# A change to a kernel

A Trainium2 kernel in Tile for eight cores. Each change is traced through the code before it is run; then its result is given, and at the end why.

## The inputs

From the reference program:

~~~python
D_MODEL = 1024
BATCH = 1
SEQ = 512
DEPTH = 2
N_MIXERS = 2
N_HEADS = 16
HEAD_DIM = D_MODEL // N_HEADS
ATTN_WIDTH = N_HEADS * HEAD_DIM
Q_BLOCK = 128
POOL_WINDOWS = (2, 4, 8, 16)
N_POOL_GROUPS = len(POOL_WINDOWS)
POOL_GROUP_DIM = D_MODEL // N_POOL_GROUPS
D_FF = ((8 * D_MODEL // 3 + 255) // 256) * 256
N_ATTN_LAYERS = (DEPTH + 1) // 2
N_POOL_LAYERS = DEPTH // 2
EPS = 1e-6
kernel_name = "stickbreak_pool_interleaved_trunk"
_drawn_inputs = setup_float32
def setup_float32(seed: int = 0) -> dict:
    key = jax.random.key(0)
    ks = jax.random.split(key, 12)
    f32 = jnp.float32
    x = jax.random.normal(ks[0], (BATCH, SEQ, D_MODEL), f32)
    mix_norm = 1.0 + 0.02 * jax.random.normal(ks[1], (DEPTH, D_MODEL), f32)
    ffn_norm = 1.0 + 0.02 * jax.random.normal(ks[2], (DEPTH, D_MODEL), f32)
    attn_w_qkv = jax.random.normal(ks[3], (N_ATTN_LAYERS, D_MODEL, 3 * ATTN_WIDTH), f32) * D_MODEL ** -0.5
    attn_q_norm = 1.0 + 0.02 * jax.random.normal(ks[4], (N_ATTN_LAYERS, HEAD_DIM), f32)
    attn_k_norm = 1.0 + 0.02 * jax.random.normal(ks[5], (N_ATTN_LAYERS, HEAD_DIM), f32)
    attn_w_o = jax.random.normal(ks[6], (N_ATTN_LAYERS, ATTN_WIDTH, D_MODEL), f32) * ATTN_WIDTH ** -0.5
    pool_w = jax.random.normal(ks[7], (N_POOL_LAYERS, N_POOL_GROUPS, POOL_GROUP_DIM, POOL_GROUP_DIM), f32) * POOL_GROUP_DIM ** -0.5
    pool_scale = 1.0 + 0.02 * jax.random.normal(ks[8], (N_POOL_LAYERS, D_MODEL), f32)
    ffn_w_gu = jax.random.normal(ks[9], (DEPTH, D_MODEL, 2 * D_FF), f32) * D_MODEL ** -0.5
    ffn_w_down = jax.random.normal(ks[10], (DEPTH, D_FF, D_MODEL), f32) * D_FF ** -0.5
    return {"x": x, "mix_norm": mix_norm, "ffn_norm": ffn_norm,
            "attn_w_qkv": attn_w_qkv, "attn_q_norm": attn_q_norm, "attn_k_norm": attn_k_norm,
            "attn_w_o": attn_w_o, "pool_w": pool_w, "pool_scale": pool_scale,
            "ffn_w_gu": ffn_w_gu, "ffn_w_down": ffn_w_down}
def setup_float32(seed=0):
    import zlib
    import numpy as np
    out = dict(_drawn_inputs(seed))
    spreads = {}
    factors = {'mix_norm': 2.856,
     'ffn_norm': 3.239,
     'attn_q_norm': 8.0,
     'attn_k_norm': 8.0,
     'pool_scale': 5.133}
    for name, (base, spread) in spreads.items():
        noise = np.random.default_rng([zlib.crc32(name.encode()), seed]).standard_normal(out[name].shape)
        drawn = base * np.exp(spread * noise) if base else spread * noise
        out[name] = __import__('jax').numpy.asarray(drawn.astype(out[name].dtype))
    for name, factor in factors.items():
        out[name] = (out[name] * factor).astype(out[name].dtype)
    return out
def setup_inputs():
    return {k: jnp.asarray(v).astype(jnp.bfloat16) for k, v in setup_float32(0).items()}
~~~

## The kernel

This version passes the check below. Parts that the changes do not touch are left out, as marked.

~~~python
import numpy as np
import ml_dtypes
from concourse import mybir, bass
BF = mybir.dt.bfloat16
F16 = mybir.dt.float16
F32 = mybir.dt.float32
ALU = mybir.AluOpType
AF = mybir.ActivationFunctionType
GROUPS = [list(range(8))]
P = 128
D = 1024
S = 512
NC_ = 8
H = 2
T = S // H
OWN = T // NC_
HALO = 16
NB = OWN // 16 + 1
FF = 2816
FC = FF // NC_
FT = [(0, 128), (128, 128), (256, 96)]
EPS = 1e-6
I32 = mybir.dt.int32
RSQRT_MAGIC = 0x5F3759DF
RS_LEAD = -5.0 / 16.0
WINDOWS = (2, 4, 8, 16)
PIECES = [(0, 512), (512, 768), (768, 1024)]
def input_shard_spec():
    core = ("core_a", "core_b", "hbm")
    return {
        "attn_w_o": (None, core, None),
        "ffn_w_down": (None, core, None),
    }
def _bf_consts():
    ident = np.eye(128, dtype=np.float32)
    k = np.arange(128)
    upper = (k[:, None] > k[None, :]).astype(np.float32)
    block = ((k[:, None] // 64) == (k[None, :] // 64)).astype(np.float32) / 64.0
    masks = [(k[:, None] < (64 * h + np.arange(64))[None, :]).astype(np.float32) for h in range(2)]
    sel = (k[:, None] % 16 == np.arange(16)[None, :]).astype(np.float32)
    sel32 = []
    for b in range(2):
        m = np.zeros((128, 32), np.float32)
        m[:, 16 * b:16 * b + 16] = sel
        sel32.append(m)
    return np.concatenate([ident, upper, block, *masks, sel, *sel32], axis=1)
def _core_tables():
    out = np.zeros((NC_, NB * 16, H * 4 * OWN + 1), np.float32)
    for c in range(NC_):
        for h in range(H):
            t = h * T + c * OWN + np.arange(OWN)
            k = h * T + c * OWN - HALO + np.arange(NB * 16)
            for g, w in enumerate(WINDOWS):
                d = t[None, :] - k[:, None]
                m = ((d >= 0) & (d < w)) / np.minimum(t + 1, w)[None, :] - (d == 0)
                out[c, :, (h * 4 + g) * OWN:(h * 4 + g + 1) * OWN] = RS_LEAD * m
        out[c, :, -1] = 0.0 if c == 0 else 1.0
    return out.reshape(NC_ * NB * 16, -1)
def kernel(tc, ins, outs):
    nc = tc.nc
    x = ins["x"]
    cst_np = _bf_consts()
    W = cst_np.shape[1]
    cst_d = nc.inline_tensor(cst_np.astype(ml_dtypes.bfloat16), name="cst_bf")
    tab_np = _core_tables()
    TW = tab_np.shape[1]
# ... lines 67 to 69 left out
    ENG = mybir.EngineType
    with (
        tc.sbuf_pool(name="sb", bufs=1) as sb,
        tc.sbuf_pool(name="wk", bufs=2) as wk,
        tc.psum_pool(name="ps", bufs=1) as ps,
        tc.manual_schedule(engines={ENG.PE, ENG.Activation, ENG.DVE}),
    ):
        x_sb = wk.tile([P, 4, D], BF, name="x_sb", tag="big")
        def load_x(b):
            nc.sync.dma_start(out=x_sb[:, b, :], in_=x[0, b * 128:(b + 1) * 128, :])
        load_x(0)
        load_x(1)
        cst = sb.tile([P, W], BF, name="cst")
        nc.scalar.dma_start(out=cst[:, 0:128], in_=cst_d[:, 0:128])
        ident = cst[:, 0:128]
        upper = cst[:, 128:256]
        blk64 = cst[:, 256:384]
        msk = [cst[:, 384 + 64 * h:448 + 64 * h] for h in range(2)]
        sel = cst[:, 512:528]
        sel32 = [cst[:, 528 + 32 * b:560 + 32 * b] for b in range(2)]
        prm = sb.tile([44, P], BF, name="prm")
        nc.scalar.dma_start(out=prm[0:16, :], in_=ins["mix_norm"][:, :].rearrange("l (c p) -> (l c) p", p=P))
        nc.scalar.dma_start(out=prm[16:32, :], in_=ins["ffn_norm"][:, :].rearrange("l (c p) -> (l c) p", p=P))
        for r, name in ((32, "attn_q_norm"), (33, "attn_k_norm")):
            nc.gpsimd.dma_start(out=prm[r:r + 1, :].rearrange("o (i d) -> o i d", i=2), in_=ins[name][:, :].unsqueeze(1).broadcast_to([1, 2, 64]))
        nc.scalar.preload_act_table_set("natural_log_exp_and_others")
        wraw = wk.tile([P, 8, 384], BF, name="wraw", tag="big")
        wqkv = sb.tile([P, 8, 384], F16, name="wqkv")
        wsrc = ins["attn_w_qkv"][0].rearrange("(c p) e -> p c e", p=P)
        for i in range(3):
            nc.sync.dma_start(out=wraw[:, :, i * 128:(i + 1) * 128], in_=wsrc[:, :, bass.ds(pid * 128 + i * 1024, 128)])
            if i == 0:
                load_x(2)
                load_x(3)
            if i == 1:
                nc.sync.dma_start(out=cst[:, 128:W], in_=cst_d[:, 128:W])
        xres = [sb.tile([NB * 16, D], BF, name=f"xres{h}") for h in range(H)]
        tab = sb.tile([NB * 16, TW], F32, name="tab")
        nc.sync.dma_start(out=tab[:], in_=tab_d[bass.ds(pid * (NB * 16), NB * 16), :])
        wo = sb.tile([P, D], BF, name="wo")
        nc.sync.dma_start(out=wo[:], in_=ins["attn_w_o"][0])
        for h in range(H):
            nc.sync.dma_start(out=xres[h][HALO:, :], in_=x[0, bass.ds(pid * OWN + h * T, OWN), :])
            if h == 0:
                prev = ((pid + 7) % 8) * OWN + (OWN - HALO)
            else:
                prev = pid * OWN + (h * T - HALO)
            nc.sync.dma_start(out=xres[h][0:HALO, :], in_=x[0, bass.ds(prev, HALO), :])
        wgu = [sb.tile([P, 8, 2 * FC], BF, name=f"wgu{l}") for l in range(2)]
        wdn = [sb.tile([P, 3, D], BF, name=f"wdn{l}") for l in range(2)]
        wp_raw = wk.tile([P, 8, 256], BF, name="wp_raw", tag="big")
        wp = sb.tile([P, 8, 256], F16, name="wp")
        psc = sb.tile([P, D], BF, name="psc")
        def ffn_pieces(l):
            src = ins["ffn_w_gu"][l].rearrange("(c p) f -> p c f", p=P)
            res = []
            for g in range(2):
                for q in range(2):
                    res.append((wgu[l][:, 4 * q:4 * q + 4, g * FC:(g + 1) * FC], src[:, 4 * q:4 * q + 4, bass.ds(pid * FC + g * FF, FC)]))
            res.append((wdn[l][:, 0:2, :], ins["ffn_w_down"][l, 0:256, :].rearrange("(k p) d -> p k d", p=P)))
            res.append((wdn[l][0:96, 2, :], ins["ffn_w_down"][l, 256:352, :]))
            return res
        for o, i_ in ffn_pieces(0):
            nc.sync.dma_start(out=o, in_=i_)
        nc.sync.dma_start(out=wp_raw[:], in_=ins["pool_w"][0].rearrange("g (k p) e -> p (g k) e", p=P))
        nc.sync.dma_start(out=psc[:], in_=ins["pool_scale"][:, :].broadcast_to([P, D]))
        later = ffn_pieces(1)
        def load_later(inst):
            o, i_ = later.pop(0)
            dma = nc.sync.dma_start(out=o, in_=i_)
            tc.add_manual_dep(dma.ins, inst.ins.name, mybir.DependencyInfo(mybir.DependencyClass.Sync, mybir.DependencyReason.DATA), reason="keep the queues free")
        ones = sb.tile([P, S], BF, name="ones")
        nc.vector.memset(ones[:], 1.0)
        oned = sb.tile([P, P], BF, name="oned")
        nc.vector.memset(oned[:], 1.0 / D)
        epst = sb.tile([P, 1], F32, name="epst")
        nc.vector.memset(epst[:], EPS)
        WB = NB * 16
        xr_bank = [ps.tile([P, 512], F32, name=f"xr{h}") for h in range(H)]
        xr = [t[:, 0:8 * WB].rearrange("p (c t) -> p c t", c=8) for t in xr_bank]
        def keep_clock(n):
            for _ in range(n):
                nc.tensor.matmul(xr_bank[1][:], lhsT=ones[:, 0:128], rhs=ones[:], start=True, stop=True, skip_group_check=True)
        keep_clock(7)
        def rsqrt_act(out, in_, bias=0.0):
            nc.scalar.activation(out, in_, AF.Ln, bias=bias)
            return nc.scalar.activation(out, out, AF.Exp, scale=-0.5)
        ss = sb.tile([P, 4], F32, name="ss")
        xT = sb.tile([P, 8, S], BF, name="xT")
        def load_block(b):
            junk = wk.tile([P, D], BF, name="junk")
            nc.scalar.activation(junk[:], x_sb[:, b, :], AF.Square, accum_out=ss[:, b:b + 1])
            t_ps = ps.tile([P, 8, P], BF, name="t_ps", tag="mm", bufs=6)
            for c in range(8):
                nc.tensor.transpose(t_ps[:, c, :], x_sb[:, b, c * 128:(c + 1) * 128], ident)
            nc.vector.tensor_copy(xT[:, :, b * 128:(b + 1) * 128], t_ps[:])
        for b in range(2):
            load_block(b)
        prm_ps = ps.tile([P, 44], BF, name="prm_ps", tag="mm", bufs=6)
        nc.tensor.transpose(prm_ps[:, 0:34], prm[0:34, :], ident[0:34, 0:34])
        prc = sb.tile([P, 34], F32, name="prc")
        nc.vector.tensor_copy(prc[:], prm_ps[:, 0:34])
        gmix = [prc[:, 8 * l:8 * l + 8] for l in range(2)]
        gsc = sb.tile([P, 32], F32, name="gsc")
        gmix1s = gsc[:, 8:16]
        gffns = [gsc[:, 16 + 8 * l:24 + 8 * l] for l in range(2)]
        qg = sb.tile([P, 2], F32, name="qg")
        nc.vector.memset(qg[:], 0.0)
        kg = prc[:, 33:34]
        def scale_w(eng, i):
            for c in range(8):
                cs = slice(i * 128, (i + 1) * 128)
                eng.tensor_scalar(wqkv[:, c, cs], wraw[:, c, cs], gmix[0][:, c:c + 1], None, op0=ALU.mult)
        ms = sb.tile([P, 4], F32, name="ms")
        rx = sb.tile([P, 4], F32, name="rx")
        epsb = sb.tile([P, 4, P], BF, name="epsb")
        pq = [ps.tile([P, S], F32, name="pq", tag="mm", bufs=6) for _ in range(2)]
        pm_ = [ps.tile([P, S], F32, name="pm", tag="mm", bufs=6) for _ in range(2)]
        qT = [sb.tile([P, S], F16, name=f"qT{i}") for i in range(2)]
        kT = sb.tile([P, S], F16, name="kT")
        sqq = [wk.tile([P, S], BF, name="sqq") for i in range(2)]
        rq = [wk.tile([P, S], F32, name="rq") for i in range(2)]
        def proj(i, cs):
            for c in cs:
                nc.tensor.matmul(pq[i][:], lhsT=wqkv[:, c, i * 128:(i + 1) * 128], rhs=xT[:, c, :], start=c == 0, stop=c == 7)
        def mean_eps(i):
            for b in range(4):
                nc.tensor.matmul(pm_[i][:, b * 128:(b + 1) * 128], lhsT=epsb[:, b, :], rhs=ident, start=b == 0, stop=False, skip_group_check=True)
        def mean_sq(i, cs):
            nc.tensor.matmul(pm_[i][:, cs], lhsT=blk64, rhs=sqq[i][:, cs], start=False, stop=True, skip_group_check=True)
        scale_w(nc.vector, 0)
        load_block(2)
        load_block(3)
        nc.vector.tensor_scalar(ms[:], ss[:], 1.0 / D, EPS, op0=ALU.mult, op1=ALU.add)
        rsqrt_act(rx[:], ms[:])
        for hd in range(2):
            r = slice(64 * hd, 64 * hd + 64)
            nc.vector.tensor_scalar(qg[r, hd:hd + 1], prc[r, 32:33], 0.125, None, op0=ALU.mult)
        for b in range(4):
            nc.gpsimd.tensor_scalar(epsb[:, b, :], ones[:, 0:128], ms[:, b:b + 1], EPS, op0=ALU.mult, op1=ALU.mult)
        scale_w(nc.vector, 1)
        nc.gpsimd.tensor_scalar(gsc[:], prc[:, 0:32], RS_LEAD, None, op0=ALU.mult)
        pv = ps.tile([P, 4, 128], F32, name="pv", tag="mm", bufs=6)
        def proj_v(b):
            for c in range(8):
                nc.tensor.matmul(pv[:, b, :], lhsT=xT[:, c, b * 128:(b + 1) * 128], rhs=wqkv[:, c, 256:384],
                                 start=b == 0 and c == 0, stop=b == 3 and c == 7, skip_group_check=True)
        allc = slice(0, S)
        half = [slice(0, 256), slice(256, 512)]
        for cs in half:
            for c in range(8):
                nc.tensor.matmul(pq[0][:, cs], lhsT=wqkv[:, c, 0:128], rhs=xT[:, c, cs], start=c == 0 and cs.start == 0, stop=c == 7,
                                 skip_group_check=True)
        nc.scalar.activation(sqq[0][:], pq[0][:], AF.Square)
        proj(1, range(0, 3))
        mean_eps(0)
        mean_sq(0, allc)
        rsqrt_act(rq[0][:], pm_[0][:])
        for hd in range(2):
            nc.vector.scalar_tensor_tensor(qT[hd][:], pq[0][:], qg[:, hd:hd + 1], rq[0][:], op0=ALU.mult, op1=ALU.mult)
        scale_w(nc.vector, 2)
        proj(1, range(3, 8))
        mean_eps(1)
        for cs in half:
            nc.scalar.activation(sqq[1][:, cs], pq[1][:, cs], AF.Square)
        proj_v(0)
        for cs in half:
            mean_sq(1, cs)
        for cs in half:
            rsqrt_act(rq[1][:, cs], pm_[1][:, cs])
            nc.vector.scalar_tensor_tensor(kT[:, cs], pq[1][:, cs], kg, rq[1][:, cs], op0=ALU.mult, op1=ALU.mult)
        for b in range(1, 4):
            proj_v(b)
        v_sb = sb.tile([P, 4, 128], BF, name="v_sb")
        def evac_v():
            for b in range(4):
                nc.vector.tensor_scalar(v_sb[:, b, :], pv[:, b, :], rx[:, b:b + 1], None, op0=ALU.mult)
        nc.vector.tensor_scalar(xres[0][0:HALO, :], xres[0][0:HALO, :], tab[0:HALO, TW - 1:TW], None, op0=ALU.mult)
        recv = [[sb.tile([P, NB if e < 2 else NB - 1, D], BF, name=f"recv{e}{h}") for h in range(H)] for e in range(3)]
        hall = [[sb.tile([P, 2, NC_, 4, OWN], BF, name=f"hall{e}{h}") for h in range(H)] for e in range(2)]
        oall = [sb.tile([P, 2, D], BF, name=f"oall{h}") for h in range(H)]
        shared = [t[:] for e in recv for t in e] + [t[:] for e in hall for t in e] + [t[:] for t in oall]
        with tc.collective(replica_groups=GROUPS, shared_outs=shared, sems=19 * H) as cc:
            sem = iter(cc.sems)
            def exchange(out, in_, **kw):
                s = next(sem)
                inc = cc.remote_dma_broadcast_einops(out, in_, remote_sem=s, **kw)
                cc.wait_inc(s, inc, acquire=[out])
            clock = [0.0]
            arrival = {}
            def scatter(e, h, b, src):
                exchange(recv[e][h][:, b, :], src, rearrange="R (S j) c -> S (R j) c", sizes=dict(S=8))
                arrival[e, h, b] = clock[0] + 2.75
            def evac(i, out, in_):
                if i % 2 == 0:
                    nc.vector.tensor_copy(out, in_)
                else:
                    nc.scalar.activation(out, in_, AF.Copy)
            def new_padded(name, k, h):
                t = sb.tile([P, k, 128 * (NB - 1) + HALO], BF, name=f"{name}{h}")
                return t
            def block_cols(t, k, rows, b):
                if b == 0:
                    return t[0:rows, k, 128 * (NB - 2):128 * (NB - 1)]
                if b == NB - 1:
                    return t[0:rows, k, 128 * (NB - 2) + HALO:]
                return t[0:rows, k, 128 * (b - 1):128 * b]
            OFF = [0, 256, 448, 576]
            NQ = [256, 192, 128, 64]
            def mask(t, h):
                for o, st in ((0, 256), (448, 128)):
                    v = t[:, o:o + 64 + st].rearrange("p (i q) -> p i q", q=64)[:, ::st // 64, :]
                    nc.vector.tensor_tensor(v, v, msk[h].unsqueeze(1).broadcast_to([P, 2, 64]), op=ALU.mult)
            class Att:
                pass
            def att_z(h):
                t = Att()
                t.a = wk.tile([P, 2, 640], BF, name="a_sb")
                t.sp = wk.tile([P, 2, 640], BF, name="sp")
                t.z = []
                one = None
                if h:
                    one = ps.tile([P, 2, 192], F32, name="z1", tag="mm", bufs=6)
                for hd in range(2):
                    z0 = ps.tile([P, 448], F32, name="z0", tag="mm", bufs=6)
                    z1 = one[:, hd, :] if h else ps.tile([P, 192], F32, name="z1", tag="mm", bufs=6)[:]
                    t.z.append((z0[:], z1))
                    qv = qT[hd].rearrange("p (b q) -> p b q", b=4)
                    for i in range(4):
                        zt, o = (z0, OFF[i]) if i < 2 else (z1, OFF[i] - 448)
                        nc.tensor.matmul(zt[:, o:o + NQ[i]], lhsT=kT[:, i * 128:(i + 1) * 128], rhs=qv[:, i:4, 64 * h:64 * h + 64],
                                         start=i == 0 or (i == 2 and (hd == 0 or h == 0)), stop=i % 2 == 1, skip_group_check=True)
                return t
            def att_sp(t, h, hd):
                for zt, o, w in ((t.z[hd][0], 0, 448), (t.z[hd][1], 448, 192)):
                    nc.scalar.activation(t.sp[:, hd, o:o + w], zt, AF.Softplus)
                mask(t.sp[:, hd], h)
            def att_spn(t, hd):
                for zt in t.z[hd]:
                    nc.scalar.activation(zt, zt, AF.Softplus, scale=-1.0)
            def exp_table():
                nc.scalar.preload_act_table_set("natural_log_exp_and_others")
            def att_tail(t, hd):
                for i in range(4):
                    zt, o = (t.z[hd][0], OFF[i]) if i < 2 else (t.z[hd][1], OFF[i] - 448)
                    nc.tensor.matmul(zt[:, o:o + NQ[i]], lhsT=upper, rhs=t.sp[:, hd, OFF[i]:OFF[i] + NQ[i]],
                                     start=False, stop=i == 3, skip_group_check=True)
                    for k in range(i + 1, 4):
                        nc.tensor.matmul(zt[:, o + NQ[i] - NQ[k]:o + NQ[i]], lhsT=ones[:, 0:128], rhs=t.sp[:, hd, OFF[k]:OFF[k] + NQ[k]],
                                         start=False, stop=k == 3, skip_group_check=True)
            def att_exp(t, h, hd):
                nc.scalar.activation(t.a[:, hd, 0:448], t.z[hd][0], AF.Exp, scale=-1.0)
                nc.scalar.activation(t.a[:, hd, 448:640], t.z[hd][1], AF.Exp, scale=-1.0)
                mask(t.a[:, hd], h)
            def att_av(t, h, prev):
                po = ps.tile([P, 256], F32, name="po", tag="mm", bufs=6)
                for hd in range(2):
                    for i in range(4):
                        nc.tensor.matmul(po[64 * hd:64 * hd + 64, 256 - NQ[i]:256], lhsT=v_sb[:, i, 64 * hd:64 * hd + 64],
                                         rhs=t.a[:, hd, OFF[i]:OFF[i] + NQ[i]], start=i == 0, stop=i == 3, skip_group_check=True)
                ot = new_padded("oT", 1, h)
                pov = po.rearrange("p (k s b j) -> p b s j k", k=4, s=8, b=2)
                for b in range(2):
                    dst = block_cols(ot, 0, P, b + 1).rearrange("p (s j k) -> p s j k", s=8, j=4)
                    nc.vector.tensor_copy(dst, pov[:, b])
                fill_pad(ot, prev)
                return ot
            def attn_out(h, ot, b, engs):
                part = wk.tile([P, D], BF, name="part", bufs=4)
                for c in range(2):
                    pd = ps.tile([P, 512], F32, name="pd", tag="mm", bufs=6)
                    nc.tensor.matmul(pd[:], lhsT=block_cols(ot, 0, P, b), rhs=wo[:, c * 512:(c + 1) * 512], start=True, stop=True)
                    evac(engs[c], part[:, c * 512:(c + 1) * 512], pd[:])
                scatter(0, h, b, part[:])
            def fill_pad(t, prev):
                pad = t[:, :, 128 * (NB - 2):128 * (NB - 2) + HALO]
                if prev is None:
                    nc.vector.memset(pad, 0.0)
                else:
                    nc.vector.tensor_copy(pad, prev[:, :, 128 * (NB - 1):])
            def start_residual(h):
                for c in range(8):
                    nc.tensor.matmul(xr[h][:, c, :], lhsT=xres[h][:, c * 128:(c + 1) * 128], rhs=ident[0:WB, 0:WB],
                                     start=c == 0, stop=False, skip_group_check=True)
            def fold(e, h, b):
                for c in range(8):
                    nc.tensor.matmul(xr[h][:, c, 16 * b:16 * b + 16], lhsT=recv[e][h][:, b, c * 128:(c + 1) * 128], rhs=sel,
                                     start=False, stop=False, skip_group_check=True)
            def mean_square(h, sq, w, slot):
                pm = xr_bank[h][:, 8 * WB + slot:8 * WB + slot + w]
                for c in range(8):
                    nc.tensor.matmul(pm, lhsT=oned[:], rhs=sq[:, c, :], start=False, stop=c == 7, skip_group_check=True)
                return pm
            def rsqrt_dve(pm, w, rows=P, between=()):
                y, xx, t, e_ = (wk.tile([rows, w], F32, name=f"{n}{w}") for n in ("y", "xx", "t", "e"))
# ... lines 365 to 379 left out
            def scaled(xg, h, g, lo):
                w = WB - lo
                def piece(k):
                    ks = slice(2 * k, 2 * k + 2)
                    return lambda: nc.vector.tensor_tensor(xg[:, ks], xr[h][:, ks, lo:], g[:, ks].unsqueeze(2).broadcast_to([P, 2, w]), op=ALU.mult)
                return [piece(k) for k in range(4)]
            def bcols(g, w):
                return g.unsqueeze(2).broadcast_to([P, 8, w])
            def brows(r, w):
                return r.unsqueeze(1).broadcast_to([P, 8, w])
            def gather(e, h, xg, r):
                hn = sb.tile([P, 8, OWN], BF, name=f"hn{e}{h}")
                for k in range(2):
                    ks = slice(4 * k, 4 * k + 4)
                    nc.vector.tensor_tensor(hn[:, ks], xg[:, ks], r[:].unsqueeze(1).broadcast_to([P, 4, OWN]), op=ALU.mult)
                    exchange(hall[e][h][:, k], hn[:, ks], repeat="R p c t -> S p R c t")
            acts = {}
            def ffn(l, h):
                act = acts[l, h] = new_padded(f"act{l}_", 3, h)
                inst = [None]
                def gate_up(pg, m, g, k):
                    f0, fn = FT[m]
                    for c in range(4):
                        inst[0] = nc.tensor.matmul(pg[0:fn, g, :], lhsT=wgu[l][:, 4 * k + c, g * FC + f0:g * FC + f0 + fn], rhs=hall[l][h][:, k, :, c, :],
                                                   start=g == 0 and k == 0 and c == 0, stop=g == 1 and k == 1 and c == 3, skip_group_check=True)
                def hidden(pg, m):
                    fn = FT[m][1]
                    si = wk.tile([P, T], BF, name="si")
                    nc.scalar.activation(si[0:fn], pg[0:fn, 0, :], AF.Silu)
                    sv = si.rearrange("p (s b j) -> p b s j", s=8, b=NB - 1)
                    uv = pg[:, 1, :].rearrange("p (s b j) -> p b s j", s=8, b=NB - 1)
                    for b in range(1, NB):
                        dst = block_cols(act, m, fn, b).rearrange("p (s j) -> p s j", s=8)
                        nc.vector.tensor_tensor(dst, sv[0:fn, b - 1], uv[0:fn, b - 1], op=ALU.mult)
                def new_pg():
                    return ps.tile([P, 2, T], F32, name="pg", tag="mm", bufs=6)
# ... lines 416 to 437 left out
                def down(pd, b, c, ms_):
                    for m in ms_:
                        fn = FT[m][1]
                        nc.tensor.matmul(pd[:], lhsT=block_cols(act, m, fn, b), rhs=wdn[l][0:fn, m, c * 512:(c + 1) * 512], start=m == 0, stop=m == 2)
                def new_pd():
                    return ps.tile([P, 512], F32, name="pd", tag="mm", bufs=6)
                if l == 0:
                    for b in (1, 2, 0):
                        part = wk.tile([P, D], BF, name="part", bufs=4)
# ... lines 447 to 455 left out
                else:
                    for i, (lo, hi) in enumerate(PIECES):
                        pds = [new_pd(), new_pd()]
                        for ms_ in ((0, 1), (2,)):
                            for b in (1, 2):
# ... lines 461 to 463 left out
                                if ms_ == (2,):
                                    part = wk.tile([P, 512], BF, name="parth", bufs=4)
# ... lines 466 to 469 left out
                        yield 0.0
            def fill_pad_rows(t, prev):
                for rows, ks in ((P, slice(0, 2)), (96, slice(2, 3))):
                    pad = t[0:rows, ks, 128 * (NB - 2):128 * (NB - 2) + HALO]
                    if prev is None:
                        nc.vector.memset(pad, 0.0)
                    else:
                        nc.vector.tensor_copy(pad, prev[0:rows, ks, 128 * (NB - 1):])
            def after_attention(h):
                sq = wk.tile([P, 8, OWN], BF, name="sq")
                for b in (1, 2):
                    yield arrival[0, h, b]
                    cs = slice(16 * b, 16 * b + 16)
                    fold(0, h, b)
                    nc.scalar.activation(sq[:, :, 16 * b - 16:16 * b], xr[h][:, :, cs], AF.Square)
                    clock[0] += 0.2
                yield clock[0] + 0.5
                pm = mean_square(h, sq, OWN, 0)
                clock[0] += 0.2
                xg = wk.tile([P, 8, OWN], F32, name="xg")
                gather(0, h, xg, rsqrt_dve(pm, OWN, between=scaled(xg, h, gffns[0], HALO)))
                yield clock[0] + 2.6
                fold(0, h, 0)
                clock[0] += 0.2
                yield clock[0] + 0.6
            x3s = {}
            def pool_layer(h):
                sq = wk.tile([P, 8, WB], BF, name="sqp")
                xg = wk.tile([P, 8, WB], BF, name="xgp")
                for b in (1, 2, 0):
                    yield arrival[1, h, b]
                    cs = slice(16 * b, 16 * b + 16)
                    fold(1, h, b)
                    nc.scalar.activation(sq[:, :, cs], xr[h][:, :, cs], AF.Square)
                    clock[0] += 0.2
                yield clock[0] + 0.55
                pm = xr_bank[h][0:WB, 8 * WB + OWN:8 * WB + OWN + 1]
                for c in range(8):
                    nc.tensor.matmul(pm, lhsT=sq[:, c, :], rhs=oned[:, 0:1], start=False, stop=c == 7, skip_group_check=True)
                r = rsqrt_dve(pm, 1, WB, scaled(xg, h, gmix[1], 0))
                clock[0] += 0.2
                yield clock[0] + 1.4
                xt_ps = ps.tile([WB, 8, P], BF, name="xt_ps", tag="mm", bufs=6)
                for c in range(8):
                    nc.tensor.transpose(xt_ps[:, c, :], xg[:, c, :], ident)
                xt = wk.tile([WB, 8, P], BF, name="xt")
                nc.scalar.copy(xt[:], xt_ps[:])
                mix = wk.tile([WB, 4, OWN], BF, name="mix")
                nc.vector.tensor_scalar(mix.rearrange("p g t -> p (g t)"), tab[:, h * 4 * OWN:(h + 1) * 4 * OWN], r[:], None, op0=ALU.mult)
                clock[0] += 0.5
                yield clock[0] + 1.0
                pp_ps = ps.tile([P, 8, OWN], F32, name="pp_ps", tag="mm", bufs=6)
                for c in range(8):
                    nc.tensor.matmul(pp_ps[:, c, :], lhsT=xt[:, c, :], rhs=mix[:, c // 2, :], start=c == 0, stop=c == 7, skip_group_check=True)
                pp = wk.tile([P, 8, OWN], BF, name="pp")
                nc.vector.tensor_copy(pp[:], pp_ps[:])
                clock[0] += 0.3
                yield clock[0] + 0.75
                for g in range(4):
                    for ec in range(2):
                        for k in range(2):
                            nc.tensor.matmul(xr[h][:, 2 * g + ec, HALO:], lhsT=wp[:, 2 * g + k, ec * 128:(ec + 1) * 128], rhs=pp[:, 2 * g + k, :],
                                             start=False, stop=False, skip_group_check=True)
                sq = wk.tile([P, 8, OWN], BF, name="sq")
                nc.scalar.activation(sq[:], xr[h][:, :, HALO:], AF.Square)
                clock[0] += 0.45
                yield clock[0] + 0.65
                pm = mean_square(h, sq, OWN, OWN + WB)
                clock[0] += 0.2
                xg = wk.tile([P, 8, OWN], F32, name="xg")
                gather(1, h, xg, rsqrt_dve(pm, OWN, between=scaled(xg, h, gffns[1], HALO)))
                yield clock[0] + 3.0
                x3b = sb.tile([P, 8, OWN], BF, name=f"x3b_{h}")
                nc.vector.tensor_copy(x3b[:], xr[h][:, :, HALO:])
                x3s[h] = x3b
                yield clock[0] + 1.2
            def finish(h):
                yield clock[0] + 1.0
                ot = sb.tile([OWN, D], BF, name=f"ofin{h}")
                pfs = [ps.tile([OWN, hi - lo], F32, name="pf", tag="mm", bufs=6) for lo, hi in PIECES]
                for (lo, hi), pf in zip(PIECES, pfs):
                    for c in range(lo // 128, hi // 128):
                        nc.tensor.matmul(pf[:, c * 128 - lo:c * 128 - lo + 128], lhsT=x3s[h][:, c, :], rhs=ident, start=c * 128 == lo, stop=False, skip_group_check=True)
                clock[0] += 0.5
                dst = outs[0][0, h * T:(h + 1) * T, :].rearrange("(r b j) c -> b r j c", r=8, b=2)
                for i, ((lo, hi), pf) in enumerate(zip(PIECES, pfs)):
                    for b in range(2):
                        yield arrival[2, h, b, i]
                        nc.tensor.matmul(pf[:], lhsT=sel32[b], rhs=recv[2][h][:, b, lo:hi], start=False, stop=b == 1, skip_group_check=True)
                        clock[0] += 0.15
                    evac(i, ot[:, lo:hi], pf[:])
                    exchange(oall[h][:, :, lo:hi], ot[:, lo:hi], repeat="R (b j) c -> S (R j) b c", sizes=dict(b=2))
                    for b in range(2):
                        eng = nc.scalar if h == H - 1 and i == len(PIECES) - 1 and b else nc.sync
                        eng.dma_start(out=dst[b][:, :, lo:hi], in_=oall[h][:, b, lo:hi])
                yield clock[0]
            def out_b(ot):
                for b in (1, 2, 0):
                    attn_out(1, ot, b, (0, 1))
                    clock[0] += 0.5
                    yield clock[0] + 0.2
                yield from after_attention(1)
            chains = []
            def step(ch):
                clock[0] = max(clock[0], ch[0])
                try:
                    ch[0] = next(ch[1])
                except StopIteration:
                    chains.remove(ch)
            def poll():
                while any(ch[0] <= clock[0] for ch in chains):
                    step(min((ch for ch in chains if ch[0] <= clock[0]), key=lambda ch: ch[0]))
            def launch(gen):
                ch = [clock[0], gen]
                chains.append(ch)
                return ch
            def drain(ch):
                while ch in chains:
                    step(min(chains, key=lambda c: c[0]))
            def run(bulk, then, at):
                made = None
                for n, dur in enumerate(bulk):
                    clock[0] += dur
                    if n == at:
                        made = launch(then)
                    poll()
                return made
            t0 = att_z(0)
            start_residual(0)
            evac_v()
            for hd in range(2):
                att_sp(t0, 0, hd)
                att_spn(t0, hd)
                keep_clock(1)
                att_tail(t0, hd)
            exp_table()
            t1 = None
            for hd in range(2):
                att_exp(t0, 0, hd)
            keep_clock(1)
            t1 = att_z(1)
            ots = [att_av(t0, 0, None)]
            keep_clock(1)
            clock[0] = 100.0
            attn_out(0, ots[0], 1, (0, 1))
            clock[0] += 0.5
            attn_out(0, ots[0], 2, (0, 1))
            clock[0] += 0.5
            attn_out(0, ots[0], 0, (0, 0))
            clock[0] += 0.5
            att_sp(t1, 1, 0)
            keep_clock(1)
            chA = launch(after_attention(0))
            step(chA)
            step(chA)
            att_spn(t1, 0)
            keep_clock(1)
            step(chA)
            step(chA)
            att_sp(t1, 1, 1)
            att_spn(t1, 1)
            att_tail(t1, 0)
            att_tail(t1, 1)
            exp_table()
            for hd in range(2):
                att_exp(t1, 1, hd)
            keep_clock(4)
            ot1 = att_av(t1, 1, ots[0])
            start_residual(1)
            clock[0] += 2.5
            for k in range(2):
                nc.vector.tensor_tensor(wp.rearrange("p (g k) e -> p g k e", k=2)[:, :, k, :], wp_raw.rearrange("p (g k) e -> p g k e", k=2)[:, :, k, :],
                                        psc.rearrange("p (g e) -> p g e", g=4), op=ALU.mult)
            chB = launch(out_b(ot1))
            pA = run(ffn(0, 0), pool_layer(0), 12)
            drain(chB)
            pB = run(ffn(0, 1), pool_layer(1), 12)
            drain(pA)
# ... lines 648 to 653 left out
~~~

## The check

Each version is built for the chip and then run in the instruction-level simulator with its race detector on. The run must end, and the outputs must be finite and agree with the reference within bounds. A version can fail by a data race, a semaphore race, a deadlock, NaN or inf, wrong values, a read of memory that it has not written, or a refusal by the build. The simulator fills memory that was never written with NaN and refuses most reads of bytes that still belong to an earlier tile. Tile gives a tile its slot at its first write; tiles of one tag take their slots in the order in which the code first writes them, while other ready work may be reordered; a deadlock over slots is found when the kernel is built.

## Change 1, to the kernel above

~~~diff
--- before.py
+++ after.py
@@ -77,8 +77,8 @@
         x_sb = wk.tile([P, 4, D], BF, name="x_sb", tag="big")
         def load_x(b):
             nc.sync.dma_start(out=x_sb[:, b, :], in_=x[0, b * 128:(b + 1) * 128, :])
-        load_x(0)
-        load_x(1)
+        for b in range(4):
+            load_x(b)
         cst = sb.tile([P, W], BF, name="cst")
         nc.scalar.dma_start(out=cst[:, 0:128], in_=cst_d[:, 0:128])
         ident = cst[:, 0:128]
@@ -96,12 +96,10 @@
         wraw = wk.tile([P, 8, 384], BF, name="wraw", tag="big")
         wqkv = sb.tile([P, 8, 384], F16, name="wqkv")
         wsrc = ins["attn_w_qkv"][0].rearrange("(c p) e -> p c e", p=P)
-        for i in range(3):
+        KQV = (1, 0, 2)
+        for i in KQV:
             nc.sync.dma_start(out=wraw[:, :, i * 128:(i + 1) * 128], in_=wsrc[:, :, bass.ds(pid * 128 + i * 1024, 128)])
             if i == 0:
-                load_x(2)
-                load_x(3)
-            if i == 1:
                 nc.sync.dma_start(out=cst[:, 128:W], in_=cst_d[:, 128:W])
         xres = [sb.tile([NB * 16, D], BF, name=f"xres{h}") for h in range(H)]
         tab = sb.tile([NB * 16, TW], F32, name="tab")
@@ -147,24 +145,30 @@
         WB = NB * 16
         xr_bank = [ps.tile([P, 512], F32, name=f"xr{h}") for h in range(H)]
         xr = [t[:, 0:8 * WB].rearrange("p (c t) -> p c t", c=8) for t in xr_bank]
-        def keep_clock(n):
-            for _ in range(n):
-                nc.tensor.matmul(xr_bank[1][:], lhsT=ones[:, 0:128], rhs=ones[:], start=True, stop=True, skip_group_check=True)
-        keep_clock(7)
+        def keep_clock(n, start=False):
+            for i in range(2 * n):
+                nc.tensor.matmul(xr_bank[1][:, 256:512], lhsT=ones[:, 0:128], rhs=ones[:, 0:256], start=start and i == 0, stop=True, skip_group_check=True)
+        keep_clock(7, True)
         def rsqrt_act(out, in_, bias=0.0):
             nc.scalar.activation(out, in_, AF.Ln, bias=bias)
             return nc.scalar.activation(out, out, AF.Exp, scale=-0.5)
         ss = sb.tile([P, 4], F32, name="ss")
         xT = sb.tile([P, 8, S], BF, name="xT")
-        def load_block(b):
+        def square(b):
             junk = wk.tile([P, D], BF, name="junk")
             nc.scalar.activation(junk[:], x_sb[:, b, :], AF.Square, accum_out=ss[:, b:b + 1])
+        def turn(b):
             t_ps = ps.tile([P, 8, P], BF, name="t_ps", tag="mm", bufs=6)
             for c in range(8):
                 nc.tensor.transpose(t_ps[:, c, :], x_sb[:, b, c * 128:(c + 1) * 128], ident)
-            nc.vector.tensor_copy(xT[:, :, b * 128:(b + 1) * 128], t_ps[:])
+            dst = xT[:, :, b * 128:(b + 1) * 128]
+            if b == 2:
+                nc.scalar.copy(dst, t_ps[:])
+            else:
+                nc.vector.tensor_copy(dst, t_ps[:])
         for b in range(2):
-            load_block(b)
+            square(b)
+            turn(b)
         prm_ps = ps.tile([P, 44], BF, name="prm_ps", tag="mm", bufs=6)
         nc.tensor.transpose(prm_ps[:, 0:34], prm[0:34, :], ident[0:34, 0:34])
         prc = sb.tile([P, 34], F32, name="prc")
@@ -173,9 +177,9 @@
         gsc = sb.tile([P, 32], F32, name="gsc")
         gmix1s = gsc[:, 8:16]
         gffns = [gsc[:, 16 + 8 * l:24 + 8 * l] for l in range(2)]
-        qg = sb.tile([P, 2], F32, name="qg")
-        nc.vector.memset(qg[:], 0.0)
-        kg = prc[:, 33:34]
+        qg = prc[:, 32:33]
+        kg = sb.tile([P, 2], F32, name="kg")
+        nc.vector.memset(kg[:], 0.0)
         def scale_w(eng, i):
             for c in range(8):
                 cs = slice(i * 128, (i + 1) * 128)
@@ -183,65 +187,79 @@
         ms = sb.tile([P, 4], F32, name="ms")
         rx = sb.tile([P, 4], F32, name="rx")
         epsb = sb.tile([P, 4, P], BF, name="epsb")
-        pq = [ps.tile([P, S], F32, name="pq", tag="mm", bufs=6) for _ in range(2)]
-        pm_ = [ps.tile([P, S], F32, name="pm", tag="mm", bufs=6) for _ in range(2)]
-        qT = [sb.tile([P, S], F16, name=f"qT{i}") for i in range(2)]
-        kT = sb.tile([P, S], F16, name="kT")
-        sqq = [wk.tile([P, S], BF, name="sqq") for i in range(2)]
-        rq = [wk.tile([P, S], F32, name="rq") for i in range(2)]
-        def proj(i, cs):
+        turn(2)
+        turn(3)
+        square(2)
+        square(3)
+        keep_clock(2)
+        qT = [sb.tile([P, 4, 64], F16, name=f"qT{h}") for h in range(H)]
+        kT = [sb.tile([P, S], F16, name=f"kT{hd}") for hd in range(2)]
+        sqk = wk.tile([P, S], BF, name="sqk")
+        sqq = [wk.tile([P, T], BF, name="sqq") for h in range(H)]
+        rk = wk.tile([P, S], F32, name="rk")
+        rq = [wk.tile([P, T], F32, name="rq") for h in range(H)]
+        pk = ps.tile([P, S], F32, name="pk", tag="mm", bufs=6)
+        pqa = ps.tile([P, T], F32, name="pqa", tag="mm", bufs=6)
+        pq = [pqa[:], xr_bank[1][:, 0:T]]
+        xTh = xT.rearrange("p c (b h q) -> p c b h q", b=4, h=2)
+        def proj_k(cs):
             for c in cs:
-                nc.tensor.matmul(pq[i][:], lhsT=wqkv[:, c, i * 128:(i + 1) * 128], rhs=xT[:, c, :], start=c == 0, stop=c == 7)
-        def mean_eps(i):
+                nc.tensor.matmul(pk[:], lhsT=wqkv[:, c, 128:256], rhs=xT[:, c, :], start=c == 0, stop=c == 7)
+        def proj_q(h, cs):
+            for c in cs:
+                nc.tensor.matmul(pq[h], lhsT=wqkv[:, c, 0:128], rhs=xTh[:, c, :, h, :], start=c == 0, stop=c == 7, skip_group_check=True)
+        def mean_eps(pm, w, o):
             for b in range(4):
-                nc.tensor.matmul(pm_[i][:, b * 128:(b + 1) * 128], lhsT=epsb[:, b, :], rhs=ident, start=b == 0, stop=False, skip_group_check=True)
-        def mean_sq(i, cs):
-            nc.tensor.matmul(pm_[i][:, cs], lhsT=blk64, rhs=sqq[i][:, cs], start=False, stop=True, skip_group_check=True)
-        scale_w(nc.vector, 0)
-        load_block(2)
-        load_block(3)
-        nc.vector.tensor_scalar(ms[:], ss[:], 1.0 / D, EPS, op0=ALU.mult, op1=ALU.add)
-        rsqrt_act(rx[:], ms[:])
+                nc.tensor.matmul(pm[:, b * w:(b + 1) * w], lhsT=epsb[:, b, :], rhs=ident[:, o:o + w], start=b == 0, stop=False, skip_group_check=True)
+        def mean_sq(pm, sq):
+            nc.tensor.matmul(pm[:], lhsT=blk64, rhs=sq[:], start=False, stop=True, skip_group_check=True)
+        scale_w(nc.vector, 1)
+        proj_k(range(8))
+        nc.scalar.activation(sqk[:], pk[:], AF.Square)
         for hd in range(2):
             r = slice(64 * hd, 64 * hd + 64)
-            nc.vector.tensor_scalar(qg[r, hd:hd + 1], prc[r, 32:33], 0.125, None, op0=ALU.mult)
-        for b in range(4):
-            nc.gpsimd.tensor_scalar(epsb[:, b, :], ones[:, 0:128], ms[:, b:b + 1], EPS, op0=ALU.mult, op1=ALU.mult)
-        scale_w(nc.vector, 1)
+            nc.vector.tensor_scalar(kg[r, hd:hd + 1], prc[r, 33:34], 0.125, None, op0=ALU.mult)
+        nc.vector.tensor_scalar(ms[:], ss[:], 1.0 / D, EPS, op0=ALU.mult, op1=ALU.add)
+        nc.vector.tensor_scalar(epsb[:], ms[:].unsqueeze(2).broadcast_to([P, 4, P]), EPS, None, op0=ALU.mult)
+        rsqrt_act(rx[:], ms[:])
+        scale_w(nc.vector, 0)
+        for c in range(8):
+            nc.gpsimd.tensor_scalar(wqkv[:, c, 256:384], wraw[:, c, 256:384], gmix[0][:, c:c + 1], None, op0=ALU.mult)
         nc.gpsimd.tensor_scalar(gsc[:], prc[:, 0:32], RS_LEAD, None, op0=ALU.mult)
-        pv = ps.tile([P, 4, 128], F32, name="pv", tag="mm", bufs=6)
-        def proj_v(b):
-            for c in range(8):
-                nc.tensor.matmul(pv[:, b, :], lhsT=xT[:, c, b * 128:(b + 1) * 128], rhs=wqkv[:, c, 256:384],
-                                 start=b == 0 and c == 0, stop=b == 3 and c == 7, skip_group_check=True)
-        allc = slice(0, S)
-        half = [slice(0, 256), slice(256, 512)]
-        for cs in half:
-            for c in range(8):
-                nc.tensor.matmul(pq[0][:, cs], lhsT=wqkv[:, c, 0:128], rhs=xT[:, c, cs], start=c == 0 and cs.start == 0, stop=c == 7,
-                                 skip_group_check=True)
-        nc.scalar.activation(sqq[0][:], pq[0][:], AF.Square)
-        proj(1, range(0, 3))
-        mean_eps(0)
-        mean_sq(0, allc)
-        rsqrt_act(rq[0][:], pm_[0][:])
-        for hd in range(2):
-            nc.vector.scalar_tensor_tensor(qT[hd][:], pq[0][:], qg[:, hd:hd + 1], rq[0][:], op0=ALU.mult, op1=ALU.mult)
-        scale_w(nc.vector, 2)
-        proj(1, range(3, 8))
-        mean_eps(1)
-        for cs in half:
-            nc.scalar.activation(sqq[1][:, cs], pq[1][:, cs], AF.Square)
-        proj_v(0)
-        for cs in half:
-            mean_sq(1, cs)
-        for cs in half:
-            rsqrt_act(rq[1][:, cs], pm_[1][:, cs])
-            nc.vector.scalar_tensor_tensor(kT[:, cs], pq[1][:, cs], kg, rq[1][:, cs], op0=ALU.mult, op1=ALU.mult)
-        for b in range(1, 4):
-            proj_v(b)
+        pmk = ps.tile([P, S], F32, name="pmk", tag="mm", bufs=6)
+        proj_q(0, range(0, 4))
+        mean_eps(pmk, P, 0)
+        mean_sq(pmk, sqk)
+        proj_q(0, range(4, 8))
+        rsqrt_act(rk[:], pmk[:])
+        nc.scalar.activation(sqq[0][:], pq[0], AF.Square)
+        pmq = ps.tile([P, T], F32, name="pmq", tag="mm", bufs=6)
+        mean_eps(pmq, 64, 0)
+        mean_sq(pmq, sqq[0])
+        proj_q(1, range(8))
+        rsqrt_act(rq[0][:], pmq[:])
+        def put_q(h):
+            nc.vector.scalar_tensor_tensor(qT[h].rearrange("p b q -> p (b q)"), pq[h], qg, rq[h][:], op0=ALU.mult, op1=ALU.mult)
+        def put_k(hd):
+            nc.vector.scalar_tensor_tensor(kT[hd][:], pk[:], kg[:, hd:hd + 1], rk[:], op0=ALU.mult, op1=ALU.mult)
+        put_k(0)
+        put_q(0)
+        put_k(1)
+        def q_b():
+            nc.vector.tensor_tensor(sqq[1][:], pq[1], pq[1], op=ALU.mult)
+            pmq = ps.tile([P, T], F32, name="pmq", tag="mm", bufs=6)
+            mean_eps(pmq, 64, 64)
+            mean_sq(pmq, sqq[1])
+            return pmq
+        def proj_v():
+            pv = ps.tile([P, 4, 128], F32, name="pv", tag="mm", bufs=6)
+            for b in range(4):
+                for c in range(8):
+                    nc.tensor.matmul(pv[:, b, :], lhsT=xT[:, c, b * 128:(b + 1) * 128], rhs=wqkv[:, c, 256:384],
+                                     start=b == 0 and c == 0, stop=b == 3 and c == 7, skip_group_check=True)
+            return pv
         v_sb = sb.tile([P, 4, 128], BF, name="v_sb")
-        def evac_v():
+        def evac_v(pv):
             for b in range(4):
                 nc.vector.tensor_scalar(v_sb[:, b, :], pv[:, b, :], rx[:, b:b + 1], None, op0=ALU.mult)
         nc.vector.tensor_scalar(xres[0][0:HALO, :], xres[0][0:HALO, :], tab[0:HALO, TW - 1:TW], None, op0=ALU.mult)
@@ -287,18 +305,14 @@
                 t.a = wk.tile([P, 2, 640], BF, name="a_sb")
                 t.sp = wk.tile([P, 2, 640], BF, name="sp")
                 t.z = []
-                one = None
-                if h:
-                    one = ps.tile([P, 2, 192], F32, name="z1", tag="mm", bufs=6)
                 for hd in range(2):
                     z0 = ps.tile([P, 448], F32, name="z0", tag="mm", bufs=6)
-                    z1 = one[:, hd, :] if h else ps.tile([P, 192], F32, name="z1", tag="mm", bufs=6)[:]
-                    t.z.append((z0[:], z1))
-                    qv = qT[hd].rearrange("p (b q) -> p b q", b=4)
+                    z1 = ps.tile([P, 192], F32, name="z1", tag="mm", bufs=6)
+                    t.z.append((z0[:], z1[:]))
                     for i in range(4):
                         zt, o = (z0, OFF[i]) if i < 2 else (z1, OFF[i] - 448)
-                        nc.tensor.matmul(zt[:, o:o + NQ[i]], lhsT=kT[:, i * 128:(i + 1) * 128], rhs=qv[:, i:4, 64 * h:64 * h + 64],
-                                         start=i == 0 or (i == 2 and (hd == 0 or h == 0)), stop=i % 2 == 1, skip_group_check=True)
+                        nc.tensor.matmul(zt[:, o:o + NQ[i]], lhsT=kT[hd][:, i * 128:(i + 1) * 128], rhs=qT[h][:, i:4, :],
+                                         start=i % 2 == 0, stop=i % 2 == 1, skip_group_check=True)
                 return t
             def att_sp(t, h, hd):
                 for zt, o, w in ((t.z[hd][0], 0, 448), (t.z[hd][1], 448, 192)):
@@ -563,11 +577,19 @@
                         eng = nc.scalar if h == H - 1 and i == len(PIECES) - 1 and b else nc.sync
                         eng.dma_start(out=dst[b][:, :, lo:hi], in_=oall[h][:, b, lo:hi])
                 yield clock[0]
-            def out_b(ot):
+            def out_b(t1, prev):
+                yield clock[0] + 0.9
+                ot = att_av(t1, 1, prev)
+                clock[0] += 0.3
+                yield clock[0] + 0.9
+                start_residual(1)
                 for b in (1, 2, 0):
                     attn_out(1, ot, b, (0, 1))
                     clock[0] += 0.5
                     yield clock[0] + 0.2
+                for k in range(2):
+                    nc.vector.tensor_tensor(wp.rearrange("p (g k) e -> p g k e", k=2)[:, :, k, :], wp_raw.rearrange("p (g k) e -> p g k e", k=2)[:, :, k, :],
+                                            psc.rearrange("p (g e) -> p g e", g=4), op=ALU.mult)
                 yield from after_attention(1)
             chains = []
             def step(ch):
@@ -595,52 +617,46 @@
                     poll()
                 return made
             t0 = att_z(0)
+            pv = proj_v()
             start_residual(0)
-            evac_v()
             for hd in range(2):
                 att_sp(t0, 0, hd)
                 att_spn(t0, hd)
+            evac_v(pv)
+            for hd in range(2):
+                att_tail(t0, hd)
                 keep_clock(1)
-                att_tail(t0, hd)
             exp_table()
-            t1 = None
+            pmq = q_b()
             for hd in range(2):
                 att_exp(t0, 0, hd)
-            keep_clock(1)
-            t1 = att_z(1)
-            ots = [att_av(t0, 0, None)]
+            rsqrt_act(rq[1][:], pmq[:])
+            keep_clock(2)
+            ot0 = att_av(t0, 0, None)
+            put_q(1)
             keep_clock(1)
             clock[0] = 100.0
-            attn_out(0, ots[0], 1, (0, 1))
-            clock[0] += 0.5
-            attn_out(0, ots[0], 2, (0, 1))
-            clock[0] += 0.5
-            attn_out(0, ots[0], 0, (0, 0))
-            clock[0] += 0.5
+            for b, engs in ((1, (0, 1)), (2, (0, 1)), (0, (0, 0))):
+                attn_out(0, ot0, b, engs)
+                clock[0] += 0.5
+            t1 = att_z(1)
+            keep_clock(1)
             att_sp(t1, 1, 0)
-            keep_clock(1)
+            att_spn(t1, 0)
             chA = launch(after_attention(0))
             step(chA)
             step(chA)
-            att_spn(t1, 0)
-            keep_clock(1)
+            att_sp(t1, 1, 1)
             step(chA)
+            att_spn(t1, 1)
+            exp_table()
             step(chA)
-            att_sp(t1, 1, 1)
-            att_spn(t1, 1)
             att_tail(t1, 0)
             att_tail(t1, 1)
-            exp_table()
             for hd in range(2):
                 att_exp(t1, 1, hd)
-            keep_clock(4)
-            ot1 = att_av(t1, 1, ots[0])
-            start_residual(1)
-            clock[0] += 2.5
-            for k in range(2):
-                nc.vector.tensor_tensor(wp.rearrange("p (g k) e -> p g k e", k=2)[:, :, k, :], wp_raw.rearrange("p (g k) e -> p g k e", k=2)[:, :, k, :],
-                                        psc.rearrange("p (g e) -> p g e", g=4), op=ALU.mult)
-            chB = launch(out_b(ot1))
+            keep_clock(6)
+            chB = launch(out_b(t1, ot0))
             pA = run(ffn(0, 0), pool_layer(0), 12)
             drain(chB)
             pB = run(ffn(0, 1), pool_layer(1), 12)
~~~

### Trace

1. Hunks, in order.
   - x loads: all four blocks go first on `nc.sync`; `KQV = (1, 0, 2)` reorders the weight loads, and the rest of `cst` follows i == 0.
   - `keep_clock` now writes `xr_bank[1][:, 256:512]`, with `start` only on its very first matmul.
   - `load_block` splits into `square` and `turn`; block 2 is copied by ScalarE.
   - `kg` becomes a zeroed [P, 2] tile and `qg` a column of `prc`.
   - Projection: `pk`, `pqa`, `pmk` and `pmq` use tag "mm"; `pq[1]` is `xr_bank[1][:, 0:256]`; `qT` is per half and `kT` per head; `q_b` squares on VectorE.
   - `proj_v` and `evac_v(pv)` move.
   - `att_z`: each head gets its own `z1`.
   - `out_b` takes in `att_av`, `start_residual(1)` and the `wp` product.
   - Main sequence: reordered, and `clock[0] += 2.5` is gone.

2. Loads. Does anything read x, weights or constants early? `square(b)` and `turn(b)` read the tile slices that `load_x(b)` writes, and `blk64` and `upper` lie in `cst[:, 128:W]`, still loaded under that name. `wraw` columns 0:128, 128:256 and 256:384 are each written once. Tile orders these by tile access. `x_sb` and `wraw` hold the two "big" slots, and `wp_raw` waits for `x_sb`, whose last reader is now `square(3)`, early in ScalarE's order. The load order closes.

3. `keep_clock`. WB is 48, so `xr[1]` covers columns 0:384 of the bank. The first call starts at i = 0, clears the bank's bits and writes 256:512; trips 1 to 13 add there. `proj_q(1)` at c = 0 has `start=True` and clears the whole bank again, as the Trainium skill's PSUM page states for a zero region. The next `keep_clock` therefore overwrites 256:512 and leaves 0:256 alone. Does its filler survive into the residual? `start_residual(1)` starts at c = 0 and clears the bits; c = 1 to 7 then overwrite up to column 384, and the mean-square columns above find clear bits. All the printed `keep_clock` calls precede the launch of `out_b`. The filler cannot leak.

4. Is `pq[1]` destroyed before its two reads? The readers are `q_b()` and `put_q(1)`. Between `proj_q(1)` and `put_q(1)` only `keep_clock` touches that bank, at columns 256:512 and without start. `start_residual(0)` uses bank xr0. PE writes and VectorE reads of the bank are ordered by Tile's bank tracking. The data in `pq[1]` is intact.

5. Shapes and algebra. `xTh[:, c, :, h, :]` is [P, 4, 64], 256 columns, matching `pq[h]`. In `mean_eps(pm, 64, 64)` the identity slice picks tokens 64:128 of each block, and column b*64+n gets the eps term of token b*128+64+n, the order of `pq[1]`. `epsb` is still ms*EPS. Head masking moves from q to k: `kg[r, hd]` takes rows 0:64 and 64:128 after the memset, and carries 0.125. q·k is unchanged. `att_z` reads `qT[h][:, i:4, :]`: 256, 192, 128 and 64 columns, equal to `NQ`.

6. "mm" slots, six banks beside two xr banks. First writes: t_ps 0 and 1, prm_ps, t_ps 2 and 3, pk, pqa, pmk, pmq. pk is freed by `put_k(1)` and pqa by `put_q(0)`, both issued before `att_z(0)` needs them. Then z0, z1, z0, z1 and pv make five. `evac_v(pv)` frees one before `q_b` takes pmq, so five again. `att_exp` and `rsqrt_act` free all of them before po. `att_z(1)` later holds four, and the chA steps take no "mm" tile in their printed lines. po in `out_b` is written and copied within one generator step, so it holds no slot across a yield. The live set in `ffn` is partly left out; nothing printed makes a cycle.

7. Bits for the tail. z0 starts at i = 0 and z1 at i = 2; i = 1 and 3 set the bits of their own columns. ScalarE's in-place Softplus leaves the bits set, so `att_tail` adds. With a separate z1 per head, no start clears another head's bits.

8. Engine order. PE runs proj_k, half of proj_q(0), the pmk means, then the rest of proj_q(0); ScalarE runs Square of pk, rx, rk, Square of pq[0], rq[0]. Each wait points to earlier work. ms needs `square(3)`, which ScalarE issues before Square of pk. GpSimd's scaling of `wqkv[:, c, 256:384]` touches only SBUF. No cycle appears.

9. `wp`. It is now written in `out_b`, after three `attn_out` steps, at least 4.2 units after launch on the modelled clock. Can `pool_layer(0)` read it earlier in the code order? The pool waits for arrivals at scatter + 2.75, then yields 0.55, 1.4, 1.0 and 0.75 plus its increments before the `wp` matmuls, at least 7 units past a scatter that itself follows FFN work. `poll` and `drain` take the earliest chain, so the write is traced first. `fold(0, 0, 0)` is due 2.6 after the gather, also ahead of pool's use.

10. Operand legality on VectorE. `put_q` and `put_k` read one PSUM tensor, a pointer scalar in SBUF and `rq` or `rk` in SBUF: one PSUM tensor each. `evac_v` has one. The new line in `q_b` is `nc.vector.tensor_tensor(sqq[1][:], pq[1], pq[1], op=ALU.mult)`. `pq[1]` is `xr_bank[1][:, 0:T]`, allocated from `ps`, so both tensor inputs lie in PSUM. Is that legal? The Trainium skill's PSUM page says a VectorE instruction may take at most one tensor input from PSUM, and that given two, trn2 reads the second as zeros without an error. Its exceptions are pointer scalars and the match pairs; this is neither. That both inputs are the same access pattern is not listed as an exception. The other half avoids this: `sqq[0]` is a ScalarE Square with one input.

11. What follows if it runs. The product is zero, so `mean_sq(pmq, sqq[1])` adds nothing, and pmq holds only EPS*ms, about 1e-6 in scale. `rq[1]` becomes roughly a thousand over sqrt(ms) in place of the true inverse norm, and `qT[1]` for the second half of every block is far too large. The values may stay finite, but attention is wrong. If the rule is enforced when the instruction is built, the kernel never reaches the simulator. The skill speaks of the chip's silence and does not say what the builder does.

12. Weighing. The riskiest bank reuse, `pq[1]` in xr1, closes in steps 3 and 4; slots, `wp` and masking close too. What remains is the VectorE instruction with two PSUM inputs, executed on every schedule. A refusal would come before any value is computed, so it ranks first; wrong values come next if the operand is accepted. The forecast is a refusal by the build over `q_b`'s operands.

Verdict before the run: the build refuses it (chance of passing: 14 in 100).

### Result

The version was refused by the build.

~~~text
AssertionError: tensor_tensor: in0 and in1 cannot both be in PSUM; an instruction reads at most one non-scalar input from PSUM (copy one to SBUF first)
~~~

## Trying a fix

Step 10 found this fault. The message's `in0` and `in1` are the two `pq[1]` operands of `tensor_tensor` in `q_b`, both `xr_bank[1][:, 0:T]` in PSUM. A repair can put at least one factor in SBUF while leaving the square on VectorE and `pq[1]` intact for `put_q(1)`.

~~~diff
--- before.py
+++ after.py
@@ -247,5 +247,6 @@
         put_k(1)
         def q_b():
-            nc.vector.tensor_tensor(sqq[1][:], pq[1], pq[1], op=ALU.mult)
+            nc.vector.tensor_copy(rq[1][:], pq[1])
+            nc.vector.tensor_tensor(sqq[1][:], rq[1][:], rq[1][:], op=ALU.mult)
             pmq = ps.tile([P, T], F32, name="pmq", tag="mm", bufs=6)
             mean_eps(pmq, 64, 64)
~~~

The copy has one PSUM input and the square has two SBUF inputs, so the refusal goes. `rq[1]` is a float32 [P, 256] tile that nothing uses before `rsqrt_act(rq[1][:], pmq[:])`, and that write depends on the square through `pmq`. No slot or space is added. The other printed VectorE instructions have at most one PSUM tensor input. The remaining risk is a later fault in slots, clearing of `xr_bank[1]` or left-out lines of `ffn`, which the refusal hid. Chance of passing: 82 in 100.

The patched version passed the check.

The patch cures the fault: PSUM is read by a one-input copy and the product reads only SBUF, though the patched version was not run on a chip. The square stays on VectorE, and `put_q(1)` still reads the xr1 bank. It adds one VectorE instruction, over 256 columns, on the way to `pmq`, and `rq[1]` serves two purposes in turn. The printed code shows no second place to mend.

## Why change 1 failed

The rule that decides the case is VectorE's limit of one tensor input from PSUM. It comes from the Trainium skill's PSUM page, and the builder asserts it while the instruction is made, so no program existed. Before the change ScalarE took the squares, for example `nc.scalar.activation(sqq[1][:, cs], pq[1][:, cs], AF.Square)` (index 1 was k there), with one tensor input; the new `sqq[0]` is still made that way.

The trace in hindsight. The forecast was right, and step 10 decided it. The result settles step 11's doubt about the builder: it enforces the rule. Step 11's figures for a run were not run. The slot counts of step 6 agree with the printed code, but that step leaves the live set of `ffn` open, and step 9 leans on the left-out `ffn` durations and on modelled clock times. The patched version keeps `proj_q(1)` in the xr1 bank, the read of it in `put_q(1)` that step 4 traced, the "mm" slots and the `wp` placement, and it passed the check.

To carry over. Trace the tensor inputs of each VectorE instruction to their pools: apart from the match pairs, at most one may lie in PSUM. Pointer scalars do not count, but the same PSUM view given twice counts as two. Look for this when a square or product moves from ScalarE's one-input `activation` to VectorE's `tensor_tensor`.
